# Hybrid encoder layer: state-space scan, Fourier mixing and gated output

A Trainium2 kernel in Tile, and a series of changes to it. Each change is traced through the code, then its result is given.

The first phase walks three blocks of tokens through rows of projection jobs, and each row runs three column pieces per job, one piece per numbered slot. `pre` and `post` hang loads, convolutions, transposes and state-space work before or behind the piece of a chosen slot, and `step` runs them in the order in which they were registered. T multiplies split high and low weights into PSUM, S and V empty the banks, G cuts masks and weights states, and the sync queue moves data. Tags with few slots, such as `t4` with six and `cb`, `H0` and `H1` with one, bound how far neighbouring units overlap; the framework derives the waits from the written order of accesses. Later phases read the stored DRAM tiles for the Fourier part, the output products and the final norm.

## The inputs

The reference program's inputs, by name, type and shape:

~~~text
x_prompt: float32 [1, 1024, 1024]
x_sample: float32 [1, 2048, 1024]
p_prompt: float32 [1, 1, 1024, 256]
p_sample: float32 [1, 1, 2048, 256]
norm_w: float32 [1, 1024]
w_in: float32 [1, 1024, 5168]
w_fmix: float32 [1, 8, 64, 64]
conv_w: float32 [1, 5, 2560]
conv_b: float32 [1, 2560]
a_log_f: float32 [1, 24]
a_log_b: float32 [1, 24]
dt_bias_f: float32 [1, 24]
dt_bias_b: float32 [1, 24]
d_skip: float32 [1, 24]
ssd_norm_w: float32 [1, 1536]
w_out: float32 [1, 2048, 1024]
w_ple_in: float32 [1, 256, 1024]
w_ple_gate: float32 [1, 1024, 1024]
final_norm_w: float32 [1024]
~~~

## The kernel

This version passes the check below. Parts that the changes do not touch are left out, as marked.

~~~python
import math
from contextlib import ExitStack
import concourse.bass as bass
import concourse.tile as tile
from concourse import mybir
from concourse.masks import make_identity
from concourse._compat import with_exitstack
F32 = mybir.dt.float32
F32R = mybir.dt.float32r
BF16 = mybir.dt.bfloat16
AF = mybir.ActivationFunctionType
ALU = mybir.AluOpType
AX = mybir.AxisListType
PSUM = bass.MemoryType.PSUM
DRAM = bass.MemoryType.DRAM
P = 128
DM = 1024
KT = DM // P
TB = 1024
NCH = TB // P
NU = 12
NG = 4
NF = 4
C_ZF, C_UF, C_ZS, C_X = 0, 512, 1024, 2560
C_B, C_C, C_DT = C_X + 1536, C_X + 2048, C_X + 2560
EPS = 1e-6
NEG = -1.0e30
BLOCKS = [
# ... lines 29 to 32 left out
SB = 342
TS = 114
def fourier_place(f):
    return 8 * (f // 2) + 4 * (f % 2)
def unit_place(u):
    g, j = divmod(u, 3)
    return 8 * (g // 2) + 4 * (g % 2) + 1 + j
@with_exitstack
def tile_hybrid_encoder(ctx: ExitStack, tc: tile.TileContext, a):
    nc = tc.nc
    V, S, G, T = nc.vector, nc.scalar, nc.gpsimd, nc.tensor
    const = ctx.enter_context(tc.tile_pool(name="const", bufs=1))
    dram = ctx.enter_context(tc.tile_pool(name="dram", bufs=1, space=DRAM))
    def col(t):
        return t.unsqueeze(len(t.shape))
    Yd = [dram.tile([P, 16, TB], F32, name=f"Yd{i}") for i in range(3)]
    UFd = [dram.tile([P, NF, n], F32, name=f"UFd{i}") for i, n in enumerate((1024, 2048))]
    ZFd = [dram.tile([P, NF, n], F32, name=f"ZFd{i}") for i, n in enumerate((1024, 2048))]
    ROWd = [dram.tile([NCH, 64, P], F32, name=f"ROWd{i}") for i in range(3)]
    EXPd = [dram.tile([NCH, 64, P], F32, name=f"EXPd{i}") for i in range(3)]
    ZSd = dram.tile([P, NU, TB], F32, name="ZSd")
    CTd = dram.tile([P, NG, TB], F32, name="CTd")
    HFd = dram.tile([P, NU, P], F32, name="HFd")
    HBd = dram.tile([P, NU, P], F32, name="HBd")
    WSd = [dram.tile([P, 7, 4, 512], F32, name=f"WSd{i}") for i in range(3)]
    PLd = dram.tile([P, 2, DM], F32, name="PLd")
    Hd = [dram.tile([P, DM], F32, name=f"Hd{i}") for i in range(24)]
    ident = const.tile([P, P], F32, name="ident")
    make_identity(nc, ident)
    ones = const.tile([P, P], F32, name="ones")
    V.memset(ones, 1.0)
    ones_r = const.tile([P, P], F32R, name="ones_r")
    S.copy(ones_r, ones)
    snw = const.tile([P, NU], F32, name="snw")
    eps = const.tile([P, 1], F32, name="eps")
    V.memset(eps, EPS)
    eps4 = const.tile([P, 1], F32, name="eps4")
    V.memset(eps4, 4.0 * EPS)
    def bcast_rows(src, n):
        return src.partition_broadcast(n)
    with ExitStack() as ph:
        up = ph.enter_context(tc.tile_pool(name="up", bufs=1))
        wp = ph.enter_context(tc.tile_pool(name="wp", bufs=2))
        t4 = ph.enter_context(tc.tile_pool(name="t4", bufs=6))
        cp = ph.enter_context(tc.tile_pool(name="cp", bufs=1))
        gp = ph.enter_context(tc.tile_pool(name="gp", bufs=2))
        sp = ph.enter_context(tc.tile_pool(name="sp", bufs=2))
        dp = ph.enter_context(tc.tile_pool(name="dp", bufs=1))
        pp = ph.enter_context(tc.tile_pool(name="pp", bufs=3, space=PSUM))
        bg = ph.enter_context(tc.tile_pool(name="bg", bufs=5, space=PSUM))
        def bank(shape, name):
            return bg.tile(shape, F32, tag="bg", name=name)
        rstd = {}
        def load_x(b, i, eng=nc.sync):
            n = min(TS, b["w"] - i * TS)
            xt = t4.tile([P, DM], F32, tag="t4", name="xt")
            r0 = b["l0"] + i * TS
            eng.dma_start(xt[:n, :], a["x"][b["seq"]][r0:r0 + n, :])
            return xt, n
        nwb = cp.tile([P, DM], F32, name="nwb")
        tri = cp.tile([P, 2, P], F32, name="tri")
        cvr = sp.tile([120, P], F32, tag="y0", name="cvr")
        cvt = cp.tile([P, 120], F32, name="cvt")
        snr = sp.tile([NU, P], F32, tag="y0", name="snr")
        d24 = sp.tile([P, 24], F32, tag="y1", bufs=1, name="d24")
        dsk = cp.tile([P, NU], F32, name="dsk")
        dtb = cp.tile([P, 1], F32, name="dtb")
        elt = cp.tile([P, NCH, NU], F32, name="elt")
        arep = cp.tile([P, 64], F32, name="arep")
        def small_in():
            nc.sync.dma_start(cvr[0:100, :], a["conv_w"][0].rearrange("k (t p) -> (k t) p", p=P))
            nc.sync.dma_start(cvr[100:120, :], a["conv_b"][0].rearrange("(t p) -> t p", p=P))
            V.memset(dtb, 0.0)
            V.memset(arep, 0.0)
            nc.sync.dma_start(dtb[0:24, :], col(a["dt_bias_f"][0]))
            nc.sync.dma_start(dtb[32:56, :], col(a["dt_bias_b"][0]))
            nc.sync.dma_start(tri, a["tri"].rearrange("k p c -> p k c"))
            nc.sync.dma_start(snr, a["ssd_norm_w"][0].rearrange("(t p) -> t p", p=P))
            nc.sync.dma_start(d24, bcast_rows(a["d_skip"][0], P))
            nc.sync.dma_start(arep[:, 0:24], bcast_rows(a["a_log_f"][0], P))
            nc.sync.dma_start(arep[:, 32:56], bcast_rows(a["a_log_b"][0], P))
        def small_constants():
            pcv = bank([P, 120], "pcv")
            T.transpose(out=pcv, in_=cvr, identity=ident[:120, :120])
            V.tensor_scalar(cvt, pcv, 0.5, None, op0=ALU.mult)
            psn = bank([P, NU], "psn")
            T.transpose(out=psn, in_=snr, identity=ident[:NU, :NU])
            V.tensor_copy(snw, psn)
            V.tensor_copy(dsk[0:64, :], d24[0:64, 0:24:2])
            V.tensor_copy(dsk[64:128, :], d24[64:128, 1:24:2])
        w_in = a["w_in"][0]
        wdt = cp.tile([P, KT, 2, 64], F32R, name="wdt")
        def dt_weights_in():
            wdr = sp.tile([P, KT, 64], F32, tag="R1", bufs=3, name="wdr")
            V.memset(wdr, 0.0)
            for d in range(2):
                nc.sync.dma_start(
                    wdr[:, :, 32 * d:32 * d + 24],
                    w_in[:, C_DT + 24 * d:C_DT + 24 * (d + 1)].rearrange("(k p) c -> p k c", p=P))
            return wdr
        def dt_weights(wdr):
            S.copy(wdt[:, :, 0, :], wdr)
            V.tensor_tensor(wdt[:, :, 1, :], wdr, wdt[:, :, 0, :].bitcast(F32), op=ALU.subtract)
        def weights_in(c0):
            raw = wp.tile([P, KT, P], F32, tag="wr", bufs=1, name="wr")
            nc.sync.dma_start(raw, w_in[:, c0:c0 + P].rearrange("(k p) c -> p k c", p=P))
            return raw
        def weights_split(raw):
            wh = wp.tile([P, KT, P], F32R, tag="wh", name="wh")
            wl = wp.tile([P, KT, P], F32R, tag="wl", name="wl")
            S.copy(wh, raw)
            G.tensor_tensor(wl, raw, wh.bitcast(F32), op=ALU.subtract)
            return wh, wl
        def weight_sums(i, s0):
            m, k, q = i // 8, i // 2 % 4, i % 2
            w = a["w_out"][0] if m < 2 else a["w_ple_gate"][0]
            us = [None if m == 2 or k == 0 else 3 * (2 * m + r) + k - 1 for r in range(2)]
            t = {}
            def load():
                t["wb"] = wb = t4.tile([P, 2, 2, 256], F32, tag="t4", name="wb")
                for r in range(2):
                    row = 4 * r + k if m == 2 else 2 * m + r if k == 0 else NF + us[r]
                    nc.sync.dma_start(wb[:, r], w[row * P:(row + 1) * P, :].rearrange(
                        "p (c x) -> p c x", c=2)[:, :, q * 256:q * 256 + 256])
            def scale():
                for r in range(2):
                    if us[r] is not None:
                        S.mul(t["wb"][:, r], t["wb"][:, r], snw[:, us[r]:us[r] + 1])
            def sums(first):
                wb = t["wb"]
                if first:
                    t["ws"] = ws = t4.tile([P, 4, 256], F32, tag="t4", name="ws")
# ... lines 165 to 170 left out
            def store():
                wb, ws = t["wb"], t["ws"]
                qs = slice(q * 256, q * 256 + 256)
                nc.sync.dma_start(WSd[m][:, 0:2, k, qs], wb[:, :, 0, :])
                nc.sync.dma_start(WSd[m][:, 6, k, qs], wb[:, 1, 1, :])
                nc.sync.dma_start(WSd[m][:, 2:6, k, qs], ws)
# ... lines 177 to 181 left out
        U = {}
        def x_normed(b, i, xn):
            xt, n = xn
            if b["n"] == "P":
                junk = sp.tile([P, DM], BF16, tag="R0", bufs=3, name="junk")
                ss = sp.tile([P, 1], F32, tag="ss", name="ss")
# ... lines 188 to 194 left out
        def x_turned(b, i, xn):
            xt, n = xn
            si = i // 3
            if i % 3 == 0:
                U[b["n"], si] = (up.tile([P, KT, SB], F32R, tag=f"uh{si}", name=f"uh{si}"),
                                 up.tile([P, KT, SB], F32R, tag=f"ul{si}", name=f"ul{si}"))
            uh, ul = U[b["n"], si]
            o = i % 3 * TS
            for k4 in range(0, KT, 4):
# ... lines 204 to 209 left out
                V.tensor_tensor(ul[:, k4:k4 + 4, o:o + n], pt[:, :, :n], hs.bitcast(F32), op=ALU.subtract)
        def gate(dst, v):
            S.activation(dst, v, AF.Tanh, scale=0.5)
            V.scalar_tensor_tensor(dst, dst, 1.0, v, op0=ALU.add, op1=ALU.mult)
        before, behind_, slot = {}, {}, [0]
        def pre(s_, fn, *args):
            assert s_ >= slot[0], (s_, slot[0])
            before.setdefault(s_, []).append((fn, args))
        def post(s_, fn, *args):
            assert s_ >= slot[0], (s_, slot[0])
            behind_.setdefault(s_, []).append((fn, args))
        def step(piece=None):
            for fn, args in before.pop(slot[0], []):
                fn(*args)
            if piece is not None:
                piece()
            for fn, args in behind_.pop(slot[0], []):
                fn(*args)
            slot[0] += 1
        class Block:
            def __init__(self, bi):
                self.bi, self.b = bi, BLOCKS[bi]
                self.first_f = self.b["n"] in ("P", "S1")
                W = self.b["w"]
                self.sbs = [(i * SB, min(SB, W - i * SB)) for i in range(3)]
            def own(self, c0, n):
                off = self.b["off"]
                lo, hi = max(c0, off), min(c0 + n, off + TB)
                return slice(lo - c0, hi - c0), slice(lo - off, hi - off)
            def entered(self, d, c):
                return c < NCH - 1 if d else c > 0 or not self.first_f
        class Job:
            def __init__(self, B, kind, i):
                self.B, self.kind, self.i = B, kind, i
                self.c0 = {"C": C_C, "B": C_B, "x": C_X, "z": C_ZS, "uf": C_UF, "zf": C_ZF, "dt": None}[kind]
                if self.c0 is not None:
                    self.c0 += i * P
                self.dst = None
            def load(self):
                self.raw = weights_in(self.c0)
            def split(self):
                self.w = weights_split(self.raw)
            def begin(self):
                b, k = self.B.b, self.kind
                if k in "CBx":
                    raw = self.dst = t4.tile([P, TB + 4], F32, tag="t4", name="raw")
# ... lines 256 to 259 left out
                elif k == "z":
                    self.dst = gp.tile([P, TB], F32, tag="zT", name="zT")
                elif k == "dt":
                    self.dst = gp.tile([P, TB], F32, tag="xT", name="dv")
                else:
                    self.dst = t4.tile([P, TB], F32, tag="t4", name="ft")
            def piece(self, si):
                if self.dst is None:
                    self.begin()
                B, k = self.B, self.kind
                c0, n = B.sbs[si]
                uh, ul = U[B.b["n"], si]
                ps = pp.tile([P, 512], F32, tag="proj", name="ps")
                if k == "dt":
                    for kt in range(KT):
                        passes = [(128, uh), (64, ul)]
                        for m, ut in passes if kt < KT - 1 else passes[::-1]:
                            T.matmul(ps[:m, :n], lhsT=wdt[:, kt, :, :].rearrange("p a c -> p (a c)")[:, :m],
                                     rhs=ut[:, kt, :n], start=(kt == 0 and m == 128),
                                     stop=(kt == KT - 1 and m == 128))
                else:
                    wh, wl = self.w
                    i = 0
                    for kt in range(KT):
                        for wt, ut in ((wh, uh), (wh, ul), (wl, uh)):
                            T.matmul(ps[:, :n], lhsT=wt[:, kt, :], rhs=ut[:, kt, :n],
                                     start=(i == 0), stop=(i == 3 * KT - 1))
                            i += 1
                s_, d_ = B.own(c0, n)
                if k in "CBx":
                    q = B.b["pad"] + c0
                    S.copy(self.dst[:, q:q + n], ps[:, :n])
                elif k == "dt":
                    S.activation(self.dst[:, d_], ps[:, s_], AF.Identity, bias=dtb)
                elif k == "uf":
                    S.copy(self.dst[:, d_], ps[:, s_])
                else:
                    gate(self.dst[:, d_], ps[:, s_])
                if si == 2:
                    self.end()
            def end(self):
                B, k, i, s_ = self.B, self.kind, self.i, slot[0]
                if k == "C":
                    B.CT[i] = CT = gp.tile([P, TB], F32, tag="CT", name="CT")
                    conv(16 + i, self.dst, CT, s_ + (2 if i else 4))
                    if B.b["n"] == "S1":
                        pre(s_ + 9, nc.sync.dma_start, CTd[:, i, :], CT)
                elif k == "B":
                    B.BT[i] = BT = t4.tile([P, TB], F32, tag="t4", name="BT")
                    conv(12 + i, self.dst, BT, s_ + (2 if i else 3))
                elif k == "x":
                    B.units[i].xT = xT = gp.tile([P, TB], F32, tag="xT", name="xT")
                    conv(i, self.dst, xT, s_ + 2)
                elif k == "z":
                    B.units[i].zT = self.dst
                elif k in ("uf", "zf"):
                    t0 = B.b["t0"]
                    pre(s_ + 2, nc.sync.dma_start, (UFd if k == "uf" else ZFd)[B.b["seq"]][:, i, t0:t0 + TB], self.dst)
                else:
                    B.dv = self.dst
        def conv(ct, raw, dst, s_):
            def taps(ks):
                for k in ks:
                    V.scalar_tensor_tensor(dst, raw[:, k:k + TB], cvt[:, 20 * k + ct:20 * k + ct + 1], dst,
                                           op0=ALU.mult, op1=ALU.add)
            def centre():
                S.activation(dst, raw[:, 2:2 + TB], AF.Identity, bias=cvt[:, 100 + ct:101 + ct],
                             scale=cvt[:, 40 + ct:41 + ct])
            def silu():
                S.activation(raw[:, 0:TB], dst, AF.Tanh)
                V.scalar_tensor_tensor(dst, raw[:, 0:TB], 1.0, dst, op0=ALU.add, op1=ALU.mult)
            pre(s_ - 1, centre)
            pre(s_, taps, (0, 1))
            pre(s_ + 1, taps, (3, 4))
            pre(s_ + 2, silu)
        def to_tokens(src, dst, c4, o=None):
            pt = bank([P, 4, P], "ptt")
            for c in range(4):
                T.transpose(out=pt[:, c, :], in_=src[:, (c4 + c) * P:(c4 + c + 1) * P], identity=ident)
            o = c4 if o is None else o
            S.copy(dst[:, o:o + 4, :], pt)
        def dt_turned(B):
            B.pv = sp.tile([P, NCH, 64], F32, tag="xw", name="pv")
            for c4 in range(0, NCH, 4):
                pt = bank([P, 4, P], "ptd")
                for c in range(4):
                    T.transpose(out=pt[:, c, :], in_=B.dv[:, (c4 + c) * P:(c4 + c + 1) * P], identity=ident)
                S.copy(B.pv[:, c4:c4 + 4, :], pt[:, :, 0:64])
                V.tensor_tensor(B.pv[:, c4:c4 + 4, :], pt[:, :, 64:128], B.pv[:, c4:c4 + 4, :], op=ALU.add)
        def dt_softplus(B, part):
            pv = B.pv
            if part:
                dtm, dmx, de, dz = B.sp
                for m in (9, 7, 5, 3):
                    V.scalar_tensor_tensor(dtm, dtm, 1.0 / m, dz, op0=ALU.add, op1=ALU.mult)
# ... lines 355 to 357 left out
                B.atm = atm = sp.tile([P, NCH, 64], F32, tag="xw", name="atm")
                V.tensor_tensor(atm, dtm, arep.unsqueeze(1).broadcast_to([P, NCH, 64]), op=ALU.mult)
                return
            dtm = sp.tile([P, NCH, 64], F32, tag="R1", bufs=3, name="dtm")
            dmx = sp.tile([P, NCH, 64], F32, tag="R0", bufs=3, name="dmx")
            de = sp.tile([P, NCH, 64], F32, tag="R0", bufs=3, name="de")
            dz = sp.tile([P, NCH, 64], F32, tag="R1", bufs=3, name="dz")
# ... lines 365 to 375 left out
        def dt_sums(B):
            atm, dtm = B.atm, B.dtm
            B.acs = acs = sp.tile([P, NCH, 64], F32, tag="y0", name="acs")
# ... lines 379 to 386 left out
            B.cd = cd = dp.tile([P, NCH, 64], F32, tag="cd", name="cd")
            S.activation(cd, ptot, AF.Exp)
            B.wd = wd = dp.tile([P, NCH, 64], F32, tag="wd", name="wd")
# ... lines 390 to 392 left out
            B.lb = lb = dp.tile([P, NCH, 64], F32, tag="lb", name="lb")
# ... lines 394 to 396 left out
        def dt_rows(B):
            rows = sp.tile([64, NCH, P], F32, tag="H1", bufs=1, name="rows")
            erow = sp.tile([64, NCH, P], F32, tag="H0", bufs=1, name="erow")
# ... lines 400 to 405 left out
            B.rows, B.erow = rows, erow
        def dt_out(B):
            nc.sync.dma_start(ROWd[B.bi].rearrange("c h l -> h c l"), B.rows)
            nc.sync.dma_start(EXPd[B.bi].rearrange("c h l -> h c l"), B.erow)
            if B.b["n"] == "S1":
                V.memset(elt, 1.0)
                for c in range(NCH - 2, -1, -1):
                    for h in range(2):
                        e = slice(h * 64, h * 64 + 64)
                        V.tensor_tensor(elt[e, c, :], elt[e, c + 1, :], B.cd[e, c + 1, 32 + h:56:2], op=ALU.mult)
        def group_tokens(B, g, c4):
            if c4 == 0:
                B.Bm[g] = gp.tile([P, NCH, P], F32, tag="Bm", name="Bm")
            to_tokens(B.BT[g], B.Bm[g], c4)
        def group_cb(B, g, c4):
            if c4 == 0:
                B.cb[g] = gp.tile([P, NCH, P], F32, tag="cb", bufs=1, name="cb")
            pc = bank([P, 4, P], "pc")
            for c in range(4):
                sl = slice((c4 + c) * P, (c4 + c + 1) * P)
                T.matmul(pc[:, c, :], lhsT=B.BT[g][:, sl], rhs=B.CT[g][:, sl], start=True, stop=True)
            S.copy(B.cb[g][:, c4:c4 + 4, :], pc)
        class Unit:
            def __init__(self, B, u):
                self.B, self.u, self.g = B, u, u // 3
            def tokens(self, c4):
                self.xm[c4] = xm = gp.tile([P, 4, P], F32, tag="xm", bufs=3, name="xm")
                to_tokens(self.xT, xm, c4, 0)
            def rows_in(self, p):
                B, u, cc = self.B, self.u, 2 * p
                self.R[p] = []
                for d in range(2):
                    hc = 32 * d + 2 * u
                    R = sp.tile([P, 2, 2, P], F32, tag=f"R{d}", bufs=3, name=f"R{d}")
# ... lines 440 to 443 left out
            def rows_cut(self, p):
                for d, R in enumerate(self.R[p]):
                    sgn = 1 if d == 0 else -1
                    G.affine_select(
                        out=R.rearrange("p c h l -> p (c h) l"), in_=R.rearrange("p c h l -> p (c h) l"),
                        pattern=[[0, 4], [sgn, P]], compare_op=ALU.is_ge, fill=NEG, base=0,
                        channel_multiplier=-sgn)
            def rows_exp(self, p):
                for d, R in enumerate(self.R[p]):
                    hc = 32 * d + 2 * self.u
                    for c in range(2):
                        for h in range(2):
                            S.activation(R[:, c, h, :], R[:, c, h, :], AF.Exp,
                                         bias=self.B.lb[:, 2 * p + c, hc + h:hc + h + 1])
            def rows_joined(self, p):
                E = self.R[p]
                V.tensor_tensor(E[0], E[0], E[1], op=ALU.add)
                V.tensor_tensor(E[0], E[0],
                                self.B.cb[self.g][:, 2 * p:2 * p + 2, :].unsqueeze(2).broadcast_to([P, 2, 2, P]),
                                op=ALU.mult)
            def diag(self, p):
# ... lines 465 to 472 left out
                if p % 2:
                    self.y[c4] = y = sp.tile([P, 4, P], F32, tag="y0", name="y")
# ... lines 475 to 477 left out
            def weighted(self, d, c4):
                hc = 32 * d + 2 * self.u
                xw = sp.tile([P, 4, 2, 64], F32, tag="xw", name="xw")
                G.tensor_tensor(
                    xw, self.xm[c4].rearrange("p c (h e) -> p c h e", h=2),
                    col(self.B.wd[:, c4:c4 + 4, hc:hc + 2]).broadcast_to([P, 4, 2, 64]), op=ALU.mult)
                self.xw[d, c4] = xw
            def states(self, d, c4):
                B, u, b = self.B, self.u, self.B.b
                if c4 == 4 * d:
                    self.H[d] = sp.tile([P, NCH, P], F32, tag=f"H{d}", bufs=1, name=f"H{d}")
                    if not B.first_f and d == 0:
                        V.tensor_copy(self.H[0][:, 0, :], self.hfirst)
                if (d, c4) == (0, 0):
                    self.hend = sp.tile([P, P], F32, tag="hend", bufs=1, name="hend")
# ... lines 493 to 515 left out
            def state_in(self):
                if not self.B.first_f:
                    self.hfirst = sp.tile([P, P], F32, tag="hfirst", bufs=1, name="hfirst")
                    nc.sync.dma_start(self.hfirst, HFd[:, self.u, :])
            def decays(self, d, c4):
                hc = 32 * d + 2 * self.u
                er = sp.tile([P, 4, P], F32, tag=f"er{d}", bufs=2, name=f"er{d}")
                for h in range(2):
                    nc.sync.dma_start(er[h * 64:h * 64 + 64],
                                      bcast_rows(EXPd[self.B.bi][c4:c4 + 4, hc + h, :], 64))
                self.er[d, c4] = er
            def across(self, c4):
# ... lines 528 to 530 left out
                for d in (1, 0):
# ... lines 532 to 537 left out
                    t = sp.tile([P, 4, P], F32, tag="y1", bufs=1, name="yt")
# ... lines 539 to 548 left out
            def out(self, c4):
                tk = slice(c4 * P, (c4 + 4) * P)
                nc.sync.dma_start(Yd[self.B.bi][:, unit_place(self.u), tk], self.y[c4].rearrange("p c l -> p (c l)"))
                if self.B.b["n"] == "S1":
                    nc.sync.dma_start(ZSd[:, self.u, tk], self.zT[:, tk])
            def plan(self, s0):
                B, g = self.B, self.g
                self.y, self.xw, self.er, self.H, self.R, self.xm = {}, {}, {}, {}, {}, {}
                if self.u % 3 == 0:
                    for k, s_ in enumerate((1, 3) if g else (4, 5)):
                        post(s0 + s_, group_tokens, B, g, 4 * k)
                    for k, s_ in enumerate((6, 7)):
                        post(s0 + s_, group_cb, B, g, 4 * k)
                for p in range(4):
                    s_ = s0 + 4 + 2 * p
                    pre(s_, self.rows_in, p)
                    pre(s_ + 2, self.rows_cut, p)
                    pre(s_ + 3, self.rows_exp, p)
                    pre(s_ + 4, self.rows_joined, p)
                    post(s_ + 5, self.diag, p)
                post(s0 + 7, self.tokens, 0)
                pre(s0 + 8, self.weighted, 0, 0)
                post(s0 + 8, self.tokens, 4)
                pre(s0 + 6, self.state_in)
                pre(s0 + 9, self.weighted, 1, 4)
                post(s0 + 9, self.states, 0, 0)
                pre(s0 + 10, self.weighted, 0, 4)
                post(s0 + 10, self.states, 1, 4)
                pre(s0 + 11, self.weighted, 1, 0)
                post(s0 + 11, self.states, 0, 4)
                post(s0 + 12, self.states, 1, 0)
                for d in (1, 0):
                    pre(s0 + 11, self.decays, d, 0)
                    pre(s0 + 13, self.decays, d, 4)
                post(s0 + 14, self.across, 0)
                pre(s0 + 16, self.gated, 0)
                pre(s0 + 17, self.out, 0)
                post(s0 + 16, self.across, 4)
                pre(s0 + 18, self.gated, 4)
                pre(s0 + 19, self.out, 4)
        def norm_piece(b, i):
            if i == 0:
                rstd[b["n"]] = dp.tile([P, 9], F32, tag="ss", bufs=1, name="ss")
                V.memset(rstd[b["n"]], 1.0)
            xn = load_x(b, i)
            pre(slot[0] + 2, norm_sum, b, i, xn)
        def norm_sum(b, i, xn):
            xt, n = xn
            ss = rstd[b["n"]]
            S.activation(xt[:n, :], xt[:n, :], AF.Square, accum_out=ss[:n, i:i + 1])
            if i == 8:
                S.activation(ss, ss, AF.Sqrt, bias=eps, scale=1.0 / DM)
                V.reciprocal(ss, ss)
        def ple_weights():
            nc.sync.dma_start(PLd, a["w_ple_in"][0].rearrange("(k p) c -> p k c", p=P))
        rows_ = []
        blocks = [Block(bi) for bi in range(3)]
        for bi, B in enumerate(blocks):
            J = lambda k, i=0: Job(B, k, i)
            B.CT, B.BT, B.Bm, B.cb = {}, {}, {}, {}
            B.units = [Unit(B, u) for u in range(NU)]
            rows_.append((B, [J("dt"), J("C"), J("B")] if bi else [J("C"), J("dt"), J("B")], "first"))
            rows_.append((B, [J("uf", 0)], None))
            others = {0: J("C", 1), 1: J("B", 1), 2: J("zf", 0), 3: J("C", 2), 4: J("B", 2), 5: J("uf", 1),
                      6: J("C", 3), 7: J("B", 3), 8: J("zf", 1), 9: J("uf", 2), 10: J("zf", 2)}
            for u in range(NU):
                rows_.append((B, [J("x", u)], u))
                rows_.append((B, [J("z", u)], None))
                if u in others:
                    rows_.append((B, [others[u]], None))
            rows_.append((B, [J("uf", 3), J("zf", 3)], "last"))
        n_, coming = 0, []
        for _, js, _ in rows_:
            for k, j in enumerate(js):
                j.last = n_ + 2 * len(js) + k
                if j.c0 is not None:
                    coming.append(j)
            n_ += 3 * len(js)
        coming[0].split_at = coming[1].split_at = -1
        for m in range(2, len(coming)):
            j, k = coming[m], coming[m - 1]
            j.split_at = max(coming[m - 2].last + 1, k.split_at + 2)
            pre(k.split_at + 1, j.load)
            pre(j.split_at, j.split)
        xs = {}
        def x_in(b, i):
            xs[b["n"], i] = load_x(b, i)
        def x_norm(b, i):
            x_normed(b, i, xs[b["n"], i])
        def x_turn(b, i):
            x_turned(b, i, xs.pop((b["n"], i)))
        def decay_rates():
            S.activation(arep, arep, AF.Exp)
            V.tensor_scalar(arep, arep, -1.0, None, op0=ALU.mult)
        with tc.manual_schedule():
            b0 = BLOCKS[0]
            x_in(b0, 0)
            nc.sync.dma_start(nwb, bcast_rows(a["norm_w"][0], P))
            x_in(b0, 1)
            x_in(b0, 2)
            coming[0].load()
            x_in(b0, 3)
            wdr = dt_weights_in()
            x_in(b0, 4)
            x_norm(b0, 0)
            x_norm(b0, 1)
            x_turn(b0, 0)
            x_norm(b0, 2)
            x_turn(b0, 1)
            coming[0].split()
            coming[1].load()
            x_in(b0, 5)
            x_norm(b0, 3)
            x_turn(b0, 2)
            dt_weights(wdr)
            coming[1].split()
            pre(0, small_in)
            post(2, small_constants)
            for i in range(3, 9):
                if i > 3:
                    pre(i - 4, x_norm, b0, i)
                if i > 5:
                    pre(i - 6, x_in, b0, i)
                post(i - 3, x_turn, b0, i)
            pre(9, decay_rates)
            for B, js, what in rows_:
                bi, s0 = B.bi, slot[0]
                if what == "first":
                    q = s0 if bi else s0 + 1
                    post(q + 7, dt_turned, B)
                    pre(q + 8, dt_softplus, B, 0)
                    pre(q + 9, dt_softplus, B, 1)
                    post(s0 + 13, dt_sums, B)
                    post(s0 + 14, dt_rows, B)
                    pre(s0 + 16, dt_out, B)
                elif what == "last" and bi < 2:
                    b = BLOCKS[bi + 1]
                    for i, s_ in enumerate((2, 3, 4, 4, 5, 6, 8, 9, 10)):
                        pre(s0 + (0, 0, 1, 2, 2, 3, 5, 6, 7)[i], x_in, b, i)
                        pre(s0 + s_ - 1, x_norm, b, i)
                        post(s0 + s_, x_turn, b, i)
                elif isinstance(what, int):
                    B.units[what].plan(s0)
                    if 2 <= what < 10:
                        weight_sums(8 * bi + what - 2, s0)
                    if what == 3 and bi == 1:
                        ple_weights()
                    if what == 6 and bi < 2:
                        for i in range(9):
                            pre(s0 + 2 * i, norm_piece, BLOCKS[bi + 1], i)
                for si in range(3):
                    for j in js:
                        step(lambda: j.piece(si))
            while before or behind_:
                step()
    R_ = dict(side="right", reuse_waits="tile")
    L_ = dict(side="left", reuse_waits="tile")
    ox = ctx.enter_context(tc.tile_pool(name="ox", bufs=1, **L_))
    wa = ctx.enter_context(tc.tile_pool(name="wa", bufs=1, **L_))
    NAMES = ("P1", "P2", "P6", "P5", "P7", "P4", "P3")
    def weight_tiles(pool, name):
        return [pool.tile([P, 4, 512], F32R, tag=f"w{x}{name}", name=f"w{x}{name}") for x in "hl"]
    first_w = {}
    def product_weights(m, names, W):
        for name in names:
            pool = wa if name in NAMES[:3] else wb
            wh, wl = first_w.pop(name, None) or weight_tiles(pool, name)
            raw = wl.bitcast(F32)
            ld = nc.sync.dma_start(raw, WSd[m][:, NAMES.index(name)])
# ... lines 718 to 732 left out
    def group_scale(y, rs):
        ssd = y.rearrange("p (r k) l -> p r k l", r=2)[:, :, 1:4, :]
        G.tensor_tensor(ssd, ssd, rs.unsqueeze(2).broadcast_to([P, 2, 3, P]), op=ALU.mult)
    with ExitStack() as ph:
        ft_ = ph.enter_context(tc.tile_pool(name="ft_", bufs=1, **R_))
        fp = ph.enter_context(tc.tile_pool(name="fp", bufs=2, **R_))
        fq = ph.enter_context(tc.tile_pool(name="fq", bufs=2, **L_))
        fc = ph.enter_context(tc.tile_pool(name="fc", bufs=1, **L_))
        fpr = ph.enter_context(tc.tile_pool(name="fpr", bufs=1, space=PSUM, **R_))
        fpl = ph.enter_context(tc.tile_pool(name="fpl", bufs=1, space=PSUM, **L_))
        shapes = dict(yv=([2048], 1, F32), Z=([2048], 1, F32), qh=([4, P], 2, F32R), ql=([4, P], 2, F32R),
                      ee=([512], 1, F32), eo=([512], 1, F32), ed=([2], 2, F32))
        def fq_tile(tag):
            shape, bufs, dt = shapes[tag]
            return fq.tile([P] + shape, dt, tag=tag, bufs=bufs, name=tag)
        fq_first = {tag: fq_tile(tag) for tag in shapes}
        def fq_next(tag):
            return fq_first.pop(tag) if tag in fq_first else fq_tile(tag)
        bd = fp.tile([P, 2, P], F32, bufs=1, name="bd")
        nc.sync.dma_start(bd, a["bdft"].rearrange("k p c -> p k c"))
        alt = fp.tile([P, 2], F32, bufs=1, name="alt")
        V.memset(alt[:, 0:1], 1.0)
        V.memset(alt[:, 1:2], -1.0)
        wbd = fp.tile([P, NF, P], F32, bufs=1, name="wbd")
# ... lines 757 to 760 left out
        def load_u(seq, f):
            U = fp.tile([P, 2048], F32, tag="U", name="U")
            n = 1024 * (seq + 1)
            nc.sync.dma_start(U[:, :n], UFd[seq][:, f, :])
            return U
        first_u = [load_u(0, 0)]
        tabs = []
        for i in range(4):
            pool = ft_ if i < 2 else fc
            th = pool.tile([P, 4, 512], F32R, bufs=1, name=f"th{i}")
            tl = pool.tile([P, 4, 512], F32R, bufs=1, name=f"tl{i}")
            tabs.append((th, tl))
        def load_table(i, ks):
            th, tl = tabs[i]
            for k in ks:
                tr_ = fp.tile([P, 512], F32, tag="traw", name="traw")
                ld = nc.sync.dma_start(tr_, a["tabs"][i, k * P:(k + 1) * P, :])
                S.copy(th[:, k, :], tr_)
                V.tensor_tensor(tl[:, k, :], tr_, th[:, k, :].bitcast(F32), op=ALU.subtract)
            return ld
# ... lines 781 to 783 left out
        y_first = ox.tile([P, 2, 8, P], F32, tag="big", name="y_first")
        first_y = [Yd[0][:, 0:8, q * P:q * P + P] for q in range(2)]
        W = {}
        order = [(0, f) for f in range(NF)] + [(1, f) for f in range(NF)]
        for step, (seq, f) in enumerate(order):
# ... lines 789 to 800 left out
            N = 1024 * (seq + 1)
            M, H = N // 2, N // 4
            kt = H // P
            def table(i, part, k):
                if N == 2048:
                    return tabs[i][part][:, k, :]
                return tabs[i % 2][part][:, k, i // 2:512:2]
            scale = 0.5 / math.sqrt(N * 64.0)
            pm = fpr.tile([P, 2, P], F32, tag="pm", name="pm")
            for i in range(2):
                T.matmul(pm[:, i, :], lhsT=bd[:, i, :], rhs=wbd[:, f, :], start=True, stop=True)
            mt = fp.tile([P, 2, P], F32, tag="mt", name="mt")
            S.activation(mt, pm, AF.Copy, scale=scale)
            mats = [mt[:, i, :] for i in range(2)]
            U = first_u.pop(0) if first_u else load_u(seq, f)
            last = step == len(order) - 1
            Z = fq_next("Z")
            nc.sync.dma_start(Z[:, :N], ZFd[seq][:, f, :])
            Ue = fp.tile([P, 1025], F32, tag="Ue", bufs=1, name="Ue")
            Uo = fp.tile([P, 1025], F32, tag="Uo", bufs=1, name="Uo")
# ... lines 821 to 824 left out
            folds = [fp.tile([P, 512], F32, tag=f"fold{i}", name=f"fold{i}") for i in range(4)]
# ... lines 826 to 831 left out
            edge = fp.tile([P, 4], F32, tag="edge", name="edge")
            V.tensor_copy(edge[:, 0:1], Ue[:, H:H + 1])
            junk = fp.tile([P, 514], BF16, tag="junk", bufs=1, name="junk")
# ... lines 835 to 837 left out
            pe = fpr.tile([P, 2], F32, tag="pm", name="pe")
# ... lines 839 to 841 left out
            if last:
                for q in range(2):
                    pb = fpr.tile([P, 2, P], F32, tag="pm", name="pb")
                    sq = fp.tile([P, 2, 3, P], F32, tag="Uo", bufs=1, name="sq")
                    sh = fp.tile([P, 2, 2, P], F32R, tag="traw", name="sh")
                    rs = fp.tile([P, 2, P], F32, tag="fold0", name="rs")
# ... lines 848 to 850 left out
            for i in range(4):
                pq = fpr.tile([P, 4, P], F32, tag="pq", bufs=2, name="pq")
# ... lines 853 to 858 left out
                pr = (fpr if i < 2 else fpl).tile([P, 512], F32, tag="pr", bufs=2 + i // 2, name="pr")
# ... lines 860 to 877 left out
            E_ = G
# ... lines 879 to 883 left out
    wb = ctx.enter_context(tc.tile_pool(name="wb", bufs=1, **L_))
    placed = {x: wb.tile([P, 4, 512], F32R, tag=f"w{x}", name=f"w{x}")
# ... lines 886 to 888 left out
    mp = ctx.enter_context(tc.tile_pool(name="mp", bufs=1, **R_))
    mps = ctx.enter_context(tc.tile_pool(name="mps", bufs=1, space=PSUM, reuse_waits="tile"))
    todo = [(bi, c) for bi in range(3) for c in range(NCH)]
    NP = len(todo) // 2
    def halves(src11, src12, src21, src22):
        A = {}
        def two(name, src):
            ah = mp.tile([P, 4, P], F32R, tag="ah", bufs=7, name="ah")
            al = mp.tile([P, 4, P], F32R, tag="al", bufs=7, name="al")
            S.copy(ah, src)
            V.tensor_tensor(al, src, ah.bitcast(F32), op=ALU.subtract)
            A[name] = (ah, al)
        def diff(x, y, op):
            t = mp.tile([P, 4, P], F32, tag="s32", bufs=3, name="s32")
            V.tensor_tensor(t, x, y, op=op)
            return t
# ... lines 905 to 918 left out
        return A
    def product(ps, A, W, op, name, first=True):
        (ah, al), (wh, wl) = A[op], W[name]
        i = 0
        for k in range(4):
            for at, wt in ((ah, wh), (ah, wl), (al, wh)):
                T.matmul(ps, lhsT=at[:, k, :], rhs=wt[:, k, :], start=(first and i == 0), stop=(i == 11),
                         skip_group_check=not first)
                i += 1
    def bank(tag, **kw):
        return mps.tile([P, 512], F32, tag=tag, name=tag, **kw)
    def kept(ps):
        t = mp.tile([P, 512], F32, tag="pu", bufs=3, name="pu")
        S.copy(t, ps)
        return t
    N0, N1 = slice(0, 512), slice(512, 1024)
    def residual(src):
        ht = mp.tile([P, DM], F32, tag="ht", bufs=4, name="ht")
        nc.sync.dma_start(ht, src)
        return ht
    def turned(i):
# ... lines 940 to 942 left out
        def turn(src, nk):
            pt = mps.tile([P, 4, P], F32, tag="sm", bufs=3, name="pt")
            for k in range(nk):
                T.transpose(out=pt[:, k, :], in_=src[:, k * P:(k + 1) * P], identity=ident)
            return pt
        def kept21():
            t = mp.tile([P, 4, P], F32, tag="s32", bufs=3, name="s32")
            S.copy(t, turn(hts[1], 4))
            return t
        A = halves(lambda: turn(hts[0], 4), lambda: turn(hts[0][:, 512:], 4), kept21, lambda: turn(hts[1][:, 512:], 4))
        for bi, c in todo[2 * i:2 * i + 2]:
            b = BLOCKS[bi]
            r0 = b["t0"] + c * P
            pl = q4.tile([P, 256], F32, tag="pl", bufs=2, name="pl")
            nc.sync.dma_start(pl, a["p"][b["seq"]][r0:r0 + P, :])
            pt = turn(pl, 2)
            eh = q4.tile([P, 2, P], F32R, tag="eh", bufs=2, name="eh")
            el = q4.tile([P, 2, P], F32R, tag="el", bufs=2, name="el")
# ... lines 961 to 964 left out
    with ExitStack() as ph:
        yp = ph.enter_context(tc.tile_pool(name="yp", bufs=1, **R_))
        hbs, behind = [], []
        def incoming(p):
            hb = yp.tile([P, 6, P], F32, tag="hb", name="hb")
            nc.sync.dma_start(hb, HBd[:, 6 * p:6 * p + 6, :])
            hbs.append(hb)
        def prepare(p, i):
            ys, hts, rss = [], [], []
            for q in range(2):
# ... lines 975 to 979 left out
                else:
                    y = yp.tile([P, 8, P], F32, tag="y", bufs=4, name="y")
                    nc.sync.dma_start(y, Yd[bi][:, 8 * p:8 * p + 8, tk])
                ys.append(y)
                if b["n"] == "S1":
                    if not behind:
                        behind.append(ox.tile([P, 2, 8, P], F32, tag="big", name="big"))
# ... lines 987 to 989 left out
                    for g in range(2):
                        po = mps.tile([P, 3, P], F32, tag="sm", bufs=3, name="po")
# ... lines 992 to 994 left out
            for q in range(2):
# ... lines 996 to 1000 left out
                sq = yp.tile([P, 2, 3, P], F32, tag="sq", bufs=1, name="sq")
                sh = yp.tile([P, 2, 2, P], F32R, tag="sh", bufs=2, name="sh")
                pb = mps.tile([P, 2, P], F32, tag="sm", bufs=3, name="pb")
                rs = yp.tile([P, 2, P], F32, tag="rs", bufs=3, name="rs")
# ... lines 1005 to 1018 left out
            def add(q, ns, ps):
                h = hts[q][:, ns]
                V.tensor_tensor(h, ps, h, op=ALU.add)
                return lambda t: G.tensor_tensor(h, h, t, op=ALU.add)
# ... lines 1023 to 1048 left out
        for n, (p, i) in enumerate(steps):
            cur, after = ready, coming
            with tc.issue_after(ld.ins):
# ... lines 1052 to 1057 left out
                else:
                    ph.close()
                    q4 = ctx.enter_context(tc.tile_pool(name="q4", bufs=1, **R_))
                    ready = turned(0)
            outputs(i, W, *cur)
            if i == NP - 1:
                W = {}
                last_w = product_weights(p + 1, NAMES, W)
    wph = ox.tile([P, 2, DM], F32R, tag="big", name="wph")
    wpl = q4.tile([P, 2, DM], F32R, name="wpl")
# ... lines 1068 to 1072 left out
    fn = q4.tile([P, DM], F32, name="fn")
    with tc.issue_after(last_w.ins):
        nc.sync.dma_start(fn, bcast_rows(a["final_norm_w"], P))
    for i in range(NP):
        (A, hts, E), ready = ready, turned(i + 1) if i + 1 < NP else None
        X, Y, Z = bank("X"), bank("Y"), bank("Z")
        ss = q4.tile([P, 2, 2], F32, tag="ss", bufs=2, name="ss")
        def finish(c, n, src, add=None):
            ns = (N0, N1)[n]
            sg = q4.tile([P, 512], F32, tag="sg", bufs=3, name="sg")
# ... lines 1083 to 1096 left out
            junk = q4.tile([P, 512], F32, tag="sg", bufs=3, name="junk")
            S.activation(junk, hts[c][:, ns], AF.Square, accum_out=ss[:, n, c:c + 1])
        def norm(cs):
            sc = slice(cs[0], cs[-1] + 1)
            rs = q4.tile([P, 2], F32, tag="rs", bufs=2, name="rs")
# ... lines 1102 to 1151 left out
_INS = ["x_prompt", "x_sample", "p_prompt", "p_sample", "norm_w", "w_in", "w_fmix", "conv_w", "conv_b", "a_log_f",
        "a_log_b", "dt_bias_f", "dt_bias_b", "d_skip", "ssd_norm_w", "w_out", "w_ple_in", "w_ple_gate", "final_norm_w"]
_OUTS = [(1, 1024, 1024), (1, 2048, 1024)]
def kernel(**inputs):
# ... lines 1156 to 1163 left out
    for n, v in host.items():
        arrays[f"in_{n}"] = v
        aps[n] = nc.dram_tensor(f"in_{n}", v.shape, F32, kind="ExternalInput").ap()
    outs = [nc.dram_tensor(f"out_{i}", s, F32, kind="ExternalOutput").ap() for i, s in enumerate(_OUTS)]
# ... lines 1168 to 1176 left out
~~~

## The check

Each version is built for the chip and then run in the instruction-level simulator with its race detector on. The run must end, and the outputs must be finite and agree with the reference within bounds. A version can fail by a data race (a PSUM bank conflict among them), a semaphore race, a deadlock, NaN or inf, wrong values, a read of memory that it has not written, or a refusal by the build. The simulator fills memory that was never written with NaN and refuses most reads of bytes that still belong to an earlier tile. Tile gives a tile its slot at its first write; tiles of one tag take their slots in the order in which the code first writes them, while other ready work may be reordered; a deadlock over slots is found when the kernel is built.

## Change 1, to the kernel above

~~~diff
--- before.py
+++ after.py
@@ -118,8 +118,15 @@
             psn = bank([P, NU], "psn")
             T.transpose(out=psn, in_=snr, identity=ident[:NU, :NU])
             V.tensor_copy(snw, psn)
+            nc.sync.dma_start(d24, bcast_rows(a["d_skip"][0], P))
             V.tensor_copy(dsk[0:64, :], d24[0:64, 0:24:2])
             V.tensor_copy(dsk[64:128, :], d24[64:128, 1:24:2])
+            V.memset(dtb, 0.0)
+            nc.sync.dma_start(dtb[0:24, :], col(a["dt_bias_f"][0]))
+            nc.sync.dma_start(dtb[32:56, :], col(a["dt_bias_b"][0]))
+            V.memset(arep, 0.0)
+            nc.sync.dma_start(arep[:, 0:24], bcast_rows(a["a_log_f"][0], P))
+            nc.sync.dma_start(arep[:, 32:56], bcast_rows(a["a_log_b"][0], P))
         w_in = a["w_in"][0]
         wdt = cp.tile([P, KT, 2, 64], F32R, name="wdt")
         def dt_weights_in():
~~~

The change makes `small_constants` load `d24` again and clear and reload `dtb` and `arep`, while `small_in` still does the same earlier. Two things are to be checked: whether every `dt` piece that takes `dtb` as its bias sees the complete values around the second memset and loads, and whether the second fill of `arep` is complete before `decay_rates` transforms it in place.

`small_in` runs at pre(0): it clears `dtb` and loads rows 0 to 23 and 32 to 55. The first block's `dt` pieces stand in slots 1, 4 and 7, and each reads the tile through `bias=dtb`. `small_constants` runs at post(2), so its memset and loads lie between the read of slot 1 and that of slot 4. On this one tile the memset waits for the first activation, the loads wait for the memset, and slot 4 waits for the loads. The Trainium skill's page "DMA: Bandwidth & Descriptors" says that only the full count of 16 means that all data has landed, and that is what a wait on a load takes. Both fills have the same source, so all three pieces add the same bias.

`arep` is cleared and refilled at post(2) too. `decay_rates` stands at pre(9), where it applies `AF.Exp` and the factor -1.0 in place, and `dt_softplus` part 1 multiplies by the result at pre(10). No fill follows slot 2, so the transformed values survive. The repeated `d24` load stands ahead of both `dsk` copies and brings the same bytes.

Verdict: it passes the check.

Result: the version passed the check.

## Change 2, to the kernel above

~~~diff
--- before.py
+++ after.py
@@ -674,18 +674,17 @@
             for B, js, what in rows_:
                 bi, s0 = B.bi, slot[0]
                 if what == "first":
-                    q = s0 if bi else s0 + 1
-                    post(q + 7, dt_turned, B)
-                    pre(q + 8, dt_softplus, B, 0)
-                    pre(q + 9, dt_softplus, B, 1)
-                    post(s0 + 13, dt_sums, B)
+                    post(s0 + 7, dt_turned, B)
+                    pre(s0 + 8, dt_softplus, B, 0)
+                    pre(s0 + 9, dt_softplus, B, 1)
+                    post(s0 + 12, dt_sums, B)
                     post(s0 + 14, dt_rows, B)
                     pre(s0 + 16, dt_out, B)
                 elif what == "last" and bi < 2:
                     b = BLOCKS[bi + 1]
                     for i, s_ in enumerate((2, 3, 4, 4, 5, 6, 8, 9, 10)):
-                        pre(s0 + (0, 0, 1, 2, 2, 3, 5, 6, 7)[i], x_in, b, i)
-                        pre(s0 + s_ - 1, x_norm, b, i)
+                        pre(s0 + s_ - (2 if i < 2 else 3), x_in, b, i)
+                        pre(s0 + s_, x_norm, b, i)
                         post(s0 + s_, x_turn, b, i)
                 elif isinstance(what, int):
                     B.units[what].plan(s0)
~~~

The change moves the first block's `dt_turned` and `dt_softplus` one slot earlier, `dt_sums` to slot 12, and retimes `x_in` and `x_norm` between blocks. Two things are to be checked: whether the first block's `B.dv` and `arep` are final when `dt_turned` and `dt_softplus` read them, and whether the six `t4` slots free in an order that lets every retimed `x_in` load proceed.

In the first block `dt` has slots 1, 4 and 7, and `end()` sets `B.dv` inside the piece of slot 7. `step` runs the post list behind the piece, so `dt_turned` at post(7) finds all of `dv`, and part 0 of `dt_softplus` at pre(8) finds `pv`. `decay_rates` and part 1 both stand at pre(9). `pre` appends, and `pre(9, decay_rates)` is called before the loop over `rows_`, so the rates are transformed first. `atm` comes from that same part 1, three slots before `dt_sums` at post(12).

Let the last row start at slot L. The loads stand at L + 0, 1, 1, 1, 2, 3, 5, 6, 7 and the turns at post L + 2, 3, 4, 4, 5, 6, 8, 9, 10. x tiles 0 to 3 and the two `ft` tiles make six. Load 4 waits for tile 0, whose norm is registered ahead of it at pre(L + 2) and whose turn follows at post(L + 2). Load 5 takes tile 1's slot, loads 6 and 7 those of tiles 2 and 3, and load 8 that of tile 4. Each slot waited for belongs to a tile whose load was issued earlier, so every load proceeds.

Verdict: it passes the check.

Result: the version passed the check.

## Change 3, to the kernel above

~~~diff
--- before.py
+++ after.py
@@ -99,31 +99,30 @@
         dtb = cp.tile([P, 1], F32, name="dtb")
         elt = cp.tile([P, NCH, NU], F32, name="elt")
         arep = cp.tile([P, 64], F32, name="arep")
-        def small_in():
+        def small_constants():
+            nc.sync.dma_start(tri, a["tri"].rearrange("k p c -> p k c"))
             nc.sync.dma_start(cvr[0:100, :], a["conv_w"][0].rearrange("k (t p) -> (k t) p", p=P))
             nc.sync.dma_start(cvr[100:120, :], a["conv_b"][0].rearrange("(t p) -> t p", p=P))
-            V.memset(dtb, 0.0)
-            V.memset(arep, 0.0)
-            nc.sync.dma_start(dtb[0:24, :], col(a["dt_bias_f"][0]))
-            nc.sync.dma_start(dtb[32:56, :], col(a["dt_bias_b"][0]))
-            nc.sync.dma_start(tri, a["tri"].rearrange("k p c -> p k c"))
-            nc.sync.dma_start(snr, a["ssd_norm_w"][0].rearrange("(t p) -> t p", p=P))
-            nc.sync.dma_start(d24, bcast_rows(a["d_skip"][0], P))
-            nc.sync.dma_start(arep[:, 0:24], bcast_rows(a["a_log_f"][0], P))
-            nc.sync.dma_start(arep[:, 32:56], bcast_rows(a["a_log_b"][0], P))
-        def small_constants():
             pcv = bank([P, 120], "pcv")
             T.transpose(out=pcv, in_=cvr, identity=ident[:120, :120])
             V.tensor_scalar(cvt, pcv, 0.5, None, op0=ALU.mult)
+            nc.sync.dma_start(snr, a["ssd_norm_w"][0].rearrange("(t p) -> t p", p=P))
             psn = bank([P, NU], "psn")
             T.transpose(out=psn, in_=snr, identity=ident[:NU, :NU])
             V.tensor_copy(snw, psn)
+            nc.sync.dma_start(d24, bcast_rows(a["d_skip"][0], P))
             V.tensor_copy(dsk[0:64, :], d24[0:64, 0:24:2])
             V.tensor_copy(dsk[64:128, :], d24[64:128, 1:24:2])
+            V.memset(dtb, 0.0)
+            nc.sync.dma_start(dtb[0:24, :], col(a["dt_bias_f"][0]))
+            nc.sync.dma_start(dtb[32:56, :], col(a["dt_bias_b"][0]))
+            V.memset(arep, 0.0)
+            nc.sync.dma_start(arep[:, 0:24], bcast_rows(a["a_log_f"][0], P))
+            nc.sync.dma_start(arep[:, 32:56], bcast_rows(a["a_log_b"][0], P))
         w_in = a["w_in"][0]
         wdt = cp.tile([P, KT, 2, 64], F32R, name="wdt")
         def dt_weights_in():
-            wdr = sp.tile([P, KT, 64], F32, tag="R1", bufs=3, name="wdr")
+            wdr = t4.tile([P, KT, 64], F32, tag="t4", name="wdr")
             V.memset(wdr, 0.0)
             for d in range(2):
                 nc.sync.dma_start(
@@ -306,7 +305,7 @@
                         pre(s_ + 9, nc.sync.dma_start, CTd[:, i, :], CT)
                 elif k == "B":
                     B.BT[i] = BT = t4.tile([P, TB], F32, tag="t4", name="BT")
-                    conv(12 + i, self.dst, BT, s_ + (2 if i else 3))
+                    conv(12 + i, self.dst, BT, s_ + (2 if i else 5))
                 elif k == "x":
                     B.units[i].xT = xT = gp.tile([P, TB], F32, tag="xT", name="xT")
                     conv(i, self.dst, xT, s_ + 2)
@@ -603,11 +602,11 @@
             nc.sync.dma_start(PLd, a["w_ple_in"][0].rearrange("(k p) c -> p k c", p=P))
         rows_ = []
         blocks = [Block(bi) for bi in range(3)]
-        for bi, B in enumerate(blocks):
+        for B in blocks:
             J = lambda k, i=0: Job(B, k, i)
             B.CT, B.BT, B.Bm, B.cb = {}, {}, {}, {}
             B.units = [Unit(B, u) for u in range(NU)]
-            rows_.append((B, [J("dt"), J("C"), J("B")] if bi else [J("C"), J("dt"), J("B")], "first"))
+            rows_.append((B, [J("dt"), J("C"), J("B")], "first"))
             rows_.append((B, [J("uf", 0)], None))
             others = {0: J("C", 1), 1: J("B", 1), 2: J("zf", 0), 3: J("C", 2), 4: J("B", 2), 5: J("uf", 1),
                       6: J("C", 3), 7: J("B", 3), 8: J("zf", 1), 9: J("uf", 2), 10: J("zf", 2)}
@@ -644,33 +643,23 @@
             b0 = BLOCKS[0]
             x_in(b0, 0)
             nc.sync.dma_start(nwb, bcast_rows(a["norm_w"][0], P))
-            x_in(b0, 1)
-            x_in(b0, 2)
+            for i in range(1, 3):
+                x_in(b0, i)
+            wdr = dt_weights_in()
             coming[0].load()
-            x_in(b0, 3)
-            wdr = dt_weights_in()
-            x_in(b0, 4)
-            x_norm(b0, 0)
-            x_norm(b0, 1)
-            x_turn(b0, 0)
-            x_norm(b0, 2)
-            x_turn(b0, 1)
+            for i in range(3):
+                x_norm(b0, i)
+                x_turn(b0, i)
+            dt_weights(wdr)
             coming[0].split()
             coming[1].load()
-            x_in(b0, 5)
-            x_norm(b0, 3)
-            x_turn(b0, 2)
-            dt_weights(wdr)
             coming[1].split()
-            pre(0, small_in)
-            post(2, small_constants)
+            small_constants()
             for i in range(3, 9):
-                if i > 3:
-                    pre(i - 4, x_norm, b0, i)
-                if i > 5:
-                    pre(i - 6, x_in, b0, i)
+                pre(max(0, i - 4), x_in, b0, i)
+                pre(i - 3, x_norm, b0, i)
                 post(i - 3, x_turn, b0, i)
-            pre(9, decay_rates)
+            pre(7, decay_rates)
             for B, js, what in rows_:
                 bi, s0 = B.bi, slot[0]
                 if what == "first":
~~~

The change moves all small loads into a prologue `small_constants`, puts `wdr` in `t4`, runs `dt` first in every block, delays the first `B` convolution and retimes the first block's `x_in` and `x_norm`. Two things are to be checked: whether `BT[0]` is finished before `group_tokens` and `group_cb` read it, and whether six `t4` slots cover `wdr`, the x tiles and the longer-lived `raw`.

The first row now gives `B` slots 2, 5 and 8, so `end` runs with `s_` at 8 and the convolution gets 13. `centre` writes `BT[0]` at pre(12), `taps` follow at pre(13) and pre(14), and `silu` finishes at pre(15). Unit 0 starts at slot 12, so `group_tokens` reads at post(16) and post(17), and `group_cb` at post(18) and post(19). The last write lies ahead of the first read, and the offsets are the same in each block.

In the prologue `t4` holds three x tiles and `wdr`, four of six slots; the three turns and `dt_weights`, all before slot 0, let them go. From then on x tile i is loaded at pre(max(0, i - 4)) and turned at post(i - 3), so at most two are alive beside the `raw` of `C` from slot 1 and that of `B` from slot 2. The fullest point in this opening is slot 12: both `raw` tiles, the `uf` 0 tile stored at pre(13), `BT[0]` and unit 0's `raw`. That is five. The longer `raw` of `B` goes at pre(15), so six slots suffice.

Verdict: it passes the check.

Result: the version passed the check.

## Change 4, to the kernel above

~~~diff
--- before.py
+++ after.py
@@ -301,7 +301,7 @@
                 B, k, i, s_ = self.B, self.kind, self.i, slot[0]
                 if k == "C":
                     B.CT[i] = CT = gp.tile([P, TB], F32, tag="CT", name="CT")
-                    conv(16 + i, self.dst, CT, s_ + (2 if i else 4))
+                    conv(16 + i, self.dst, CT, s_ + (2 if i else 5))
                     if B.b["n"] == "S1":
                         pre(s_ + 9, nc.sync.dma_start, CTd[:, i, :], CT)
                 elif k == "B":
@@ -607,14 +607,16 @@
             J = lambda k, i=0: Job(B, k, i)
             B.CT, B.BT, B.Bm, B.cb = {}, {}, {}, {}
             B.units = [Unit(B, u) for u in range(NU)]
-            rows_.append((B, [J("dt"), J("C"), J("B")] if bi else [J("C"), J("dt"), J("B")], "first"))
+            rows_.append((B, [J("dt"), J("C"), J("B")] if bi else [J("C"), J("B"), J("dt")], "first"))
             rows_.append((B, [J("uf", 0)], None))
+            if not bi:
+                rows_.append((B, [J("zf", 0)], None))
             others = {0: J("C", 1), 1: J("B", 1), 2: J("zf", 0), 3: J("C", 2), 4: J("B", 2), 5: J("uf", 1),
                       6: J("C", 3), 7: J("B", 3), 8: J("zf", 1), 9: J("uf", 2), 10: J("zf", 2)}
             for u in range(NU):
                 rows_.append((B, [J("x", u)], u))
                 rows_.append((B, [J("z", u)], None))
-                if u in others:
+                if u in others and (bi or u != 2):
                     rows_.append((B, [others[u]], None))
             rows_.append((B, [J("uf", 3), J("zf", 3)], "last"))
         n_, coming = 0, []
@@ -648,7 +650,6 @@
             x_in(b0, 2)
             coming[0].load()
             x_in(b0, 3)
-            wdr = dt_weights_in()
             x_in(b0, 4)
             x_norm(b0, 0)
             x_norm(b0, 1)
@@ -658,11 +659,12 @@
             coming[0].split()
             coming[1].load()
             x_in(b0, 5)
+            wdr = dt_weights_in()
             x_norm(b0, 3)
             x_turn(b0, 2)
-            dt_weights(wdr)
             coming[1].split()
             pre(0, small_in)
+            pre(2, dt_weights, wdr)
             post(2, small_constants)
             for i in range(3, 9):
                 if i > 3:
@@ -674,17 +676,17 @@
             for B, js, what in rows_:
                 bi, s0 = B.bi, slot[0]
                 if what == "first":
-                    q = s0 if bi else s0 + 1
+                    q = s0 if bi else s0 + 2
                     post(q + 7, dt_turned, B)
                     pre(q + 8, dt_softplus, B, 0)
                     pre(q + 9, dt_softplus, B, 1)
-                    post(s0 + 13, dt_sums, B)
-                    post(s0 + 14, dt_rows, B)
-                    pre(s0 + 16, dt_out, B)
+                    post(q + 13, dt_sums, B)
+                    post(q + 14, dt_rows, B)
+                    pre(q + 16, dt_out, B)
                 elif what == "last" and bi < 2:
                     b = BLOCKS[bi + 1]
                     for i, s_ in enumerate((2, 3, 4, 4, 5, 6, 8, 9, 10)):
-                        pre(s0 + (0, 0, 1, 2, 2, 3, 5, 6, 7)[i], x_in, b, i)
+                        pre(s0 + s_ - (2 if i < 2 else 3), x_in, b, i)
                         pre(s0 + s_ - 1, x_norm, b, i)
                         post(s0 + s_, x_turn, b, i)
                 elif isinstance(what, int):
~~~

The change puts the first block's `dt` last, moves its `zf` 0 row forward from unit 2, defers the `wdr` work, and retimes the first `C` convolution and `x_in`. Two things are to be checked: whether unit 2's `across` has finished reading single-buffered `H0` and `H1` before unit 3's `states` must write them, and whether `t4` slots free in time for the retimed loads.

Without its `zf` row unit 2 has slots 33 to 38 only, so unit 3 starts at slot 39, six behind it. `H0` and `H1` have `bufs=1`. Unit 2's `across` stands at post(47) and post(49), and unit 3's `states(0, 0)` takes `H0` at post(48), so V would have to wait there for the matmuls of post(49) on T; but something earlier stops the kernel. The retimed `x_in` loads begin at slot 117 and are not reached.

Unit 3 opens group 1, and at post(45) its `group_cb` issues `S.copy(B.cb[g][:, c4:c4 + 4, :], pc)` into `cb`, which has `bufs=1`. Group 0's `cb` keeps that slot until unit 2's `rows_joined(3)` reads it on V, at pre(47). That read needs `E[0]` from `rows_exp(3)`, which S runs at pre(46).

Under `tc.manual_schedule()` S takes its work in written order, and the Trainium skill's page "PSUM — Partial Sum Buffer" calls the ScalarE queue strict FIFO. The copy waits for V, V waits for the exponentials, and the exponentials stand behind the copy on S. The one `cb` slot never frees.

Verdict: it deadlocks.

Result: the version deadlocked.

~~~text
DeadlockException: Deadlock detected!
Tile cb_2509 (needed by I-2515, InstTensorCopy from kernel.py::427) is waiting for a slot of tag 'cb' (without tag= or offset=, a tile's tag is its name) of pool 'gp' (bufs=1); all of that tag's slots are held by cb_1135.
Tile R0_2594 (needed by I-2595, InstDMACopy from kernel.py::440) is waiting for a slot of tag 'R0' (without tag= or offset=, a tile's tag is its name) of pool 'sp' (bufs=3); all of that tag's slots are held by R0_2328, R0_2334, R0_2462.
Tile po0_2638 (needed by I-2639, InstMatmult from kernel.py::536) is waiting for a slot of tag 'bg' of pool 'bg' (bufs=5); all of that tag's slots are held by pc_2510, pc_2571, pd_2566, po1_2630, ptt_2578.
If the tiles on a line above must be live at the same time, raise bufs= for their tag or give some of them another tag.
[cut]
~~~

## Change 5, to the kernel above

~~~diff
--- before.py
+++ after.py
@@ -301,7 +301,7 @@
                 B, k, i, s_ = self.B, self.kind, self.i, slot[0]
                 if k == "C":
                     B.CT[i] = CT = gp.tile([P, TB], F32, tag="CT", name="CT")
-                    conv(16 + i, self.dst, CT, s_ + (2 if i else 4))
+                    conv(16 + i, self.dst, CT, s_ + (2 if i else 5))
                     if B.b["n"] == "S1":
                         pre(s_ + 9, nc.sync.dma_start, CTd[:, i, :], CT)
                 elif k == "B":
@@ -607,8 +607,10 @@
             J = lambda k, i=0: Job(B, k, i)
             B.CT, B.BT, B.Bm, B.cb = {}, {}, {}, {}
             B.units = [Unit(B, u) for u in range(NU)]
-            rows_.append((B, [J("dt"), J("C"), J("B")] if bi else [J("C"), J("dt"), J("B")], "first"))
+            rows_.append((B, [J("dt"), J("C"), J("B")] if bi else [J("C"), J("B"), J("dt")], "first"))
             rows_.append((B, [J("uf", 0)], None))
+            if not bi:
+                rows_.append((B, [J("zf", 0)], None))
             others = {0: J("C", 1), 1: J("B", 1), 2: J("zf", 0), 3: J("C", 2), 4: J("B", 2), 5: J("uf", 1),
                       6: J("C", 3), 7: J("B", 3), 8: J("zf", 1), 9: J("uf", 2), 10: J("zf", 2)}
             for u in range(NU):
@@ -658,11 +660,12 @@
             coming[0].split()
             coming[1].load()
             x_in(b0, 5)
+            wdr = dt_weights_in()
             x_norm(b0, 3)
             x_turn(b0, 2)
-            dt_weights(wdr)
             coming[1].split()
             pre(0, small_in)
+            pre(2, dt_weights, wdr)
             post(2, small_constants)
             for i in range(3, 9):
                 if i > 3:
@@ -674,17 +677,17 @@
             for B, js, what in rows_:
                 bi, s0 = B.bi, slot[0]
                 if what == "first":
-                    q = s0 if bi else s0 + 1
+                    q = s0 if bi else s0 + 2
                     post(q + 7, dt_turned, B)
                     pre(q + 8, dt_softplus, B, 0)
                     pre(q + 9, dt_softplus, B, 1)
-                    post(s0 + 13, dt_sums, B)
-                    post(s0 + 14, dt_rows, B)
-                    pre(s0 + 16, dt_out, B)
+                    post(q + 13, dt_sums, B)
+                    post(q + 14, dt_rows, B)
+                    pre(q + 16, dt_out, B)
                 elif what == "last" and bi < 2:
                     b = BLOCKS[bi + 1]
                     for i, s_ in enumerate((2, 3, 4, 4, 5, 6, 8, 9, 10)):
-                        pre(s0 + (0, 0, 1, 2, 2, 3, 5, 6, 7)[i], x_in, b, i)
+                        pre(s0 + s_ - (2 if i < 2 else 3), x_in, b, i)
                         pre(s0 + s_ - 1, x_norm, b, i)
                         post(s0 + s_, x_turn, b, i)
                 elif isinstance(what, int):
~~~

The change puts the first block's `dt` last, adds an early `zf` 0 row while keeping the later one, loads `wdr` twice, and retimes `dt_weights`, the first `C` convolution and `x_in`. Two things are to be checked: whether both `zf` 0 stores leave the same complete values in `ZFd`, and whether the `R1` slots release both `wdr` tiles in time for `dtm` and `dz`.

The early `zf` 0 row has slots 12 to 14 and its store stands at pre(16). Unit 2 starts at slot 33, so the second job has slots 39 to 41 and its store stands at pre(43). Each is its own `Job` with its own `ft` tile. Both take the columns at `C_ZF`, the same `U` tiles, whose last turn is at post(5), the same three `sbs` and the same `gate`. `end()` registers each store only after the third piece, so both send complete and equal values to one slice of `ZFd`. The Fourier phase loads that slice into `Z` after this phase.

`R1` has three slots. The first `wdr` has no reader, since the name is rebound, and frees after its own writes. The second is read by `dt_weights` at pre(2), ahead of the first `dt` piece, which is third in its row and so in slot 2. `q` is 2, so `dtm` and `dz` come at pre(10). Both `wdr` tiles are done by then and the third slot was never used, so two slots are there. Unit 0's `rows_in` starts only at pre(19), behind `dt_out` at pre(18). In the last row, starting at slot L, load 4 at pre(L + 2) waits for x tile 0, turned at post(L + 2), and the later loads likewise wait for tiles loaded before them.

Verdict: it passes the check.

Result: the version passed the check.

## Change 6, on top of change 3

~~~diff
--- before.py
+++ after.py
@@ -602,7 +602,7 @@
             nc.sync.dma_start(PLd, a["w_ple_in"][0].rearrange("(k p) c -> p k c", p=P))
         rows_ = []
         blocks = [Block(bi) for bi in range(3)]
-        for B in blocks:
+        for bi, B in enumerate(blocks):
             J = lambda k, i=0: Job(B, k, i)
             B.CT, B.BT, B.Bm, B.cb = {}, {}, {}, {}
             B.units = [Unit(B, u) for u in range(NU)]
@@ -663,18 +663,17 @@
             for B, js, what in rows_:
                 bi, s0 = B.bi, slot[0]
                 if what == "first":
-                    q = s0 if bi else s0 + 1
-                    post(q + 7, dt_turned, B)
-                    pre(q + 8, dt_softplus, B, 0)
-                    pre(q + 9, dt_softplus, B, 1)
-                    post(s0 + 13, dt_sums, B)
+                    post(s0 + 7, dt_turned, B)
+                    pre(s0 + 8, dt_softplus, B, 0)
+                    pre(s0 + 9, dt_softplus, B, 1)
+                    post(s0 + 12, dt_sums, B)
                     post(s0 + 14, dt_rows, B)
                     pre(s0 + 16, dt_out, B)
                 elif what == "last" and bi < 2:
                     b = BLOCKS[bi + 1]
                     for i, s_ in enumerate((2, 3, 4, 4, 5, 6, 8, 9, 10)):
-                        pre(s0 + (0, 0, 1, 2, 2, 3, 5, 6, 7)[i], x_in, b, i)
-                        pre(s0 + s_ - 1, x_norm, b, i)
+                        pre(s0 + s_ - (2 if i < 2 else 3), x_in, b, i)
+                        pre(s0 + s_, x_norm, b, i)
                         post(s0 + s_, x_turn, b, i)
                 elif isinstance(what, int):
                     B.units[what].plan(s0)
~~~

The change drops the first block's one-slot offset for `dt_turned` and `dt_softplus`, moves `dt_sums` to slot 12, and retimes `x_in` and `x_norm` between blocks. Two things are to be checked: whether `B.dv`, `arep` and `atm` are each final before `dt_turned`, `dt_softplus` and `dt_sums` read them, and whether `t4` slots free in an order that lets every retimed `x_in` load proceed.

In the version it starts from, `dt` leads the first row and has slots 0, 3 and 6. `end()` sets `B.dv` in slot 6, and `dt_turned` now stands at post(7). `arep` is filled by `small_constants` in the prologue, transformed by `decay_rates` at pre(7), and read by `dt_softplus` part 1 at pre(9). That part also writes `atm`, and `dt_sums` reads it at post(12). Each writer stands ahead of its reader in the written order.

With the last row starting at slot L, the loads stand at L + 0, 1, 1, 1, 2, 3, 5, 6, 7. Each norm is at the pre of the slot whose post holds its turn, so it still comes first. x tiles 0 to 3 and the two `ft` tiles take six slots. Load 4 waits for the turn of tile 0 at post(L + 2), load 5 for that of tile 1, and loads 6, 7 and 8 use the slots of tiles 2, 3 and 4. At L + 8 `t4` holds x tiles 6 to 8, the `raw` of `C` and `B`, and at most the `zf` tile stored at pre(L + 7): six again. No slot waited for depends on a later load.

Verdict: it passes the check.

Result: the version passed the check.
